# A change to a kernel

A Trainium2 kernel in raw Bass. Each change is traced through the code before it is run; then its result is given, and at the end why.

## The inputs

From the reference program:

~~~python
D_MODEL = 1024
BATCH = 1
SEQ = 512
DEPTH = 1
MEM_LEN = 256
A_HEADS = 4
A_QK_DIM = 64
A_V_DIM = 2 * A_QK_DIM
B_HEADS = 4
B_HEAD_DIM = 64
DILATED_PATTERNS = ((128, 1), (512, 4), (2048, 16))
DILATED_BLK = 128
C_HEADS = 4
C_HEAD_DIM = 64
IDX_HEADS = 8
IDX_DIM = 64
TOPK_MAX = 256
IN_SPLITS = (
    A_HEADS * 2 * A_QK_DIM,
    A_HEADS * 2 * A_QK_DIM,
    A_HEADS * A_V_DIM,
    B_HEADS * B_HEAD_DIM,
    B_HEADS * B_HEAD_DIM,
    B_HEADS * B_HEAD_DIM,
    C_HEADS * C_HEAD_DIM,
    C_HEADS * C_HEAD_DIM,
    C_HEADS * C_HEAD_DIM,
    IDX_HEADS * IDX_DIM,
    IDX_DIM,
    IDX_HEADS,
)
N_IN = 3656
MIX_WIDTH = A_HEADS * A_V_DIM + B_HEADS * B_HEAD_DIM + C_HEADS * C_HEAD_DIM
REL_BUCKETS = 32
REL_MAX_DIST = 2048
N_BIAS_HEADS = A_HEADS + B_HEADS + C_HEADS
MEM_HEADS = 4
MEM_HEAD_DIM = D_MODEL // MEM_HEADS
D_FF = 2816
CONV_WIDTH = 3
Q_BLK = 128
EPS = 1e-6
NEG = -1e30
DEPTH_2 = 2
RMS_EPS = 1e-6
MACARON_WEIGHT = 0.5
N_ODD = DEPTH_2 // 2
def setup_inputs(seed=0):
    out = dict(first_inputs(seed))
    for name, value in second_inputs(seed + 1).items():
        if name != "x":
            out[name + "_2"] = value
    return out
def setup_inputs(seed=0):
    import zlib
    import numpy as np
    out = dict(_drawn_inputs(seed))
    spreads = {}
    factors = {'lam_q1': 8.0,
     'norm_mem': 3.576,
     'pool_scale_2': 3.64,
     'mla_q_norm_g_2': 8.0,
     'mla_kv_norm_g_2': 8.0}
    for name, (base, spread) in spreads.items():
        noise = np.random.default_rng([zlib.crc32(name.encode()), seed]).standard_normal(out[name].shape)
        drawn = base * np.exp(spread * noise) if base else spread * noise
        out[name] = __import__('jax').numpy.asarray(drawn.astype(out[name].dtype))
    for name, factor in factors.items():
        out[name] = (out[name] * factor).astype(out[name].dtype)
    return out
~~~

## The kernel

This version passes the check below. Parts that the changes do not touch are left out, as marked.

~~~python
import math
from contextlib import ExitStack
import numpy as np
import concourse.bass as bass
from concourse import mybir
F32 = mybir.dt.float32
F32R = mybir.dt.float32r
ALU = mybir.AluOpType
ACT = mybir.ActivationFunctionType
AX_X = mybir.AxisListType.X
P = 128
D = 1024
DC = D // P
T = 512
QT = T // P
M = 256
# ... lines 17 to 29 left out
STREAM = [
    ("mixer", 32), ("mixer_out", 8), ("memory_kv", 16), ("memory_q", 8), ("memory_out", 8),
    ("conv_up", 2 * FC), ("conv_down", 3 * DC),
    ("ffn0_up", 2 * FC), ("ffn0_down", 3 * DC), ("pool_hyena", 16), ("pool_hyena_out", 8),
    ("ffn1_up", 2 * FC), ("ffn1_down", 3 * DC), ("ffn2_up", 2 * FC), ("ffn2_down", 3 * DC),
    ("mla_down", 4), ("mla_heads", 8), ("mla_out", 8), ("ffn3_up", 2 * FC), ("ffn3_down", 3 * DC),
]
PACKS, PACK_BASE = 0, {}
for _name, _n in STREAM:
    PACK_BASE[_name] = PACKS
    PACKS += _n
AHEAD = 3
OUTPUTS = [
    ("mixer", 32), ("mixer_out", 8), ("memory_kv", 16), ("memory_q", 8), ("memory_out", 8),
    ("conv_up", 2 * FC), ("conv_down", 8), ("ffn0_up", 2 * FC), ("ffn0_down", 8), ("pool_hyena", 16),
    ("pool_hyena_out", 8), ("ffn1_up", 2 * FC), ("ffn1_down", 8), ("ffn2_up", 2 * FC),
    ("ffn2_down", 8), ("mla_down", 4), ("mla_out", 8), ("ffn3_up", 2 * FC), ("ffn3_down", 8),
]
OUT_BASE, _o = {}, 0
for _name, _n in OUTPUTS:
    OUT_BASE[_name] = _o
    _o += _n
COLS = {}
_c = 0
for _name, _n in [
    ("norm_mix", 8), ("norm_mem", 8), ("norm_memkv", 8), ("norm_ffn", 8), ("norm_final", 8),
    ("norm_g", 48), ("final_norm_g", 8), ("subln", 1), ("q_norm", 2), ("kv_norm", 1), ("pool_scale", 4),
    ("conv_w", 3 * 2 * FC), ("conv_b", 2 * FC), ("hyena_w", 36), ("hyena_b", 12),
    ("filter_b", 3), ("filter_freq", 3), ("neg_time", 4), ("dft_weight", 1), ("nyquist", 4),
]:
    COLS[_name] = _c
    _c += _n
N_COLS = _c
COLS_OF_SET = [COLS["norm_mix"], COLS["norm_mem"], COLS["norm_ffn"], N_COLS] + \
    [COLS["norm_g"] + 8 * _n for _n in range(1, 6)] + [COLS["final_norm_g"]]
AQ, AK, BQ, BK, CQ, CK, IQ, IK, IW, AV, BV, CV = 0, 4, 8, 10, 12, 14, 16, 20, 21, 22, 26, 28
N_MIXER = 30
MIX_ORDER = [IQ, IQ + 1, IQ + 2, IQ + 3, IK, IW] + list(range(AV, N_MIXER)) + list(range(AQ, IQ)) + [30, 31]
MIX_VALUES = 6
IDX_FROM = 7
BIAS_FROM = 3
TURN_FROM = 19
TOP_FROM = 12
def top_rounds(n):
    return range(8 * (n - TOP_FROM) // 3, 8 * (n + 1 - TOP_FROM) // 3) if n >= TOP_FROM else range(0)
def value(i, step, const):
    return const if i is None else i * step + const
def every_other(t):
    at = 2 * P * (t % 2) + t // 2
    return slice(at, at + 2 * P - 1, 2)
MLA_ORDER = (2, 0, 1, 3)
# ... lines 81 to 86 stand in the diff
class Order:
    def __init__(self, engine, sem):
        self.engine, self.sem, self.n, self.i, self.per = engine, sem, 0, None, 0
    def __call__(self, ins):
        ins.then_inc(self.sem, 1)
        self.n += 1
        self.engine.wait_ge(self.sem, value(self.i, self.per, self.n))
    def loop(self, i, per):
        self.i, self.per, self.begin = i, per, self.n
    def end(self, times):
        assert self.n - self.begin == self.per, (self.n - self.begin, self.per)
        self.n, self.i = self.begin + times * self.per, None
def build_program(nc, A, out):
    ctx = ExitStack()
    def sem(name):
        return ctx.enter_context(nc.semaphore(name))
    def region(start):
        place = {"at": start}
        def put(name, shape, dt=F32):
            n = 4
            for s in shape[1:]:
                n *= s
            n = (n + 31) // 32 * 32
            t = nc.alloc_sbuf_tensor_at(name, shape, dt, offset=place["at"])
            place["at"] += n
            return t
        return put, place
    start = (nc.sbuf_base + 63) // 64 * 64
# ... lines 115 to 121 left out
    rstd = put("rstd", [P, T])
# ... lines 123 to 173 left out
    mem = put("mem", [P, DC, M])
    mem_hi = put("mem_hi", [P, DC, M], F32R)
    mem_lo = put("mem_lo", [P, DC, M], F32R)
    mem_sq = nc.alloc_sbuf_tensor_at("mem_sq", [P, DC, M], F32, offset=m2["at"])
    memv_f = put("memv_f", [P, DC, M])
    mem_k = put("mem_k", [P, DC, M])
    mem_v = put("mem_v", [P, 2, D])
    mem_q = put("mem_q", [P, DC, T])
    rstd_mem = put("rstd_mem", [P, M])
# ... lines 183 to 186 left out
    mprobs = put("mprobs", [P, 4, M])
# ... lines 188 to 291 left out
    ps = ctx.enter_context(nc.psum_tensor("ps", [P, 8, T], F32))
# ... lines 293 to 297 left out
    packs_used = sem("packs_used")
    outs_done = sem("outs_done")
# ... lines 300 to 303 left out
    chunk_ready = sem("chunk_ready")
# ... lines 305 to 345 left out
    mem_rooted = sem("mem_rooted")
# ... lines 347 to 350 left out
    memv_stored = sem("memv_stored")
# ... lines 352 to 436 left out
        def before(self, u):
            return max([0] + [v + 1 for v in range(u) if set(self.slots(v)) & set(self.slots(u))])
        def turned_at(self, s):
            return [u for u in range(self.units) if u + self.lag(u) == s]
        def heads_at(self, s, later):
            return [u // 4 for u in self.turned_at(s - later) if u % 4 == 3]
        def steps(self, later):
            return range(self.units + self.lag(self.units - 1) + later)
        def exps_before(self, u):
            return sum(self.maps(v) for v in range(u))
    att1 = Attend("mixer", 48, 1, lambda u: 2 if u < 16 else 1,
                  lambda u: [2 * (u % 2), 2 * (u % 2) + 1] if u < 16 else [u % 4],
                  lambda u: [2 * (u % 3), 2 * (u % 3) + 1] if u < 16 else [(u + 4) % 6], lambda u: 3)
    att2 = Attend("memory", 16, 2, lambda u: 1, lambda u: [(0, 1, STAT)[u % 3]], lambda u: [u % 4], lambda u: 3)
    def query_parts(n):
        source = raw[:, n % 2, :]
        slot = n % 4
        plain = source.rearrange("p (qh c x) -> p c qh x", c=2, x=P)[:, :, :, 0:64]
        parts = [(lambda w: w[:, slot, 0:4 * P].rearrange("p (c qh x) -> p c qh x", c=2, x=64), plain)]
        for side in range(2):
            for c in range(2):
                at = 4 * P + 2 * P * side + P * c
                turned = source.rearrange("p (q h c x) -> p c h q x", q=2, c=2, x=P)[:, c, :, :, 64 + 32 * side:96 + 32 * side]
                parts.append((lambda w, at=at: w[:, slot, at:at + P].rearrange("p (h q x) -> p h q x", h=2, q=2), turned))
        return parts
    block = ctx.enter_context(nc.Block())
    LIN = (lin_hi, lin_lo)
    @block.sync
# ... lines 465 to 474 stand in the diff
        def load(n, i):
            m = value(i, 4, n)
            if i is not None or n >= 2:
                sp.wait_ge(low_split, value(i, 4, n - 1))
            sp.dma_start(raw[:, n % 2, :], A["packs"][bass.ds(m, 1), :, :].rearrange("a p f -> p (a f)")
                         if i is not None else A["packs"][pack_at(n)]).then_inc(raw_arrived[n % 2], 16)
        load_x(0)
# ... lines 482 to 490 stand in the diff
            load(n, None)
        with sp.Fori(hyena // 4 - 4, mla // 4 - 8) as i:
            for n in range(32, 36):
                load(n, i)
        for n in range(mla, mla + 4):
            load(n, None)
        def load_heads(n, packs, columns):
            sp.wait_ge(low_split, n - 1)
            sp.dma_start(raw[:, n % 2, :].rearrange("p (s c) -> p s c", s=len(packs)),
                         A["packs"][heads + packs[0]:heads + packs[-1] + 1, :, columns].rearrange("s p c -> p s c")
                         ).then_inc(raw_arrived[n % 2], 16)
        heads = PACK_BASE["mla_heads"]
        load_heads(heads, range(8), slice(4 * P, 5 * P))
        load_heads(heads + 1, range(8), slice(5 * P, 6 * P))
        for g in range(4):
            load_heads(heads + 2 + g, range(2 * g, 2 * g + 2), slice(0, 4 * P))
        for n in (heads + 6, heads + 7):
            load(n, None)
        with sp.Fori(heads // 4 - 6, PACKS // 4 - 8) as i:
            for n in range(32, 36):
                load(n, i)
        for n in range(PACKS, PACKS + AHEAD):
            load(n, None)
        sp.wait_ge(stored, 16 * DC)
    @block.gpsimd
    def _(pool):
        def split_low(n, i):
            pool.wait_ge(high_split, value(i, 4, n + 1))
            pool.tensor_tensor(wlo[:, n % 4, :], raw[:, n % 2, :], whi[:, n % 4, :].bitcast(F32),
                               ALU.subtract).then_inc(low_split, 1)
        mixer_packs = PACK_BASE["mixer_out"]
        with pool.Fori(0, mixer_packs // 4) as i:
            for n in range(4):
                split_low(n, i)
        for n in range(mixer_packs, mixer_packs + AHEAD):
# ... lines 526 to 531 left out
        queries = PACK_BASE["mla_heads"] + 2
        times, rest = divmod(queries - mixer_packs - AHEAD, 4)
        with pool.Fori(0, times) as i:
            for n in range(4):
                split_low(mixer_packs + AHEAD + n, i)
# ... lines 537 to 544 left out
        times, rest = divmod(PACKS + AHEAD - queries - 4, 4)
        with pool.Fori(0, times) as i:
            for n in range(4):
                split_low(queries + 4 + n, i)
        for n in range(PACKS + AHEAD - rest, PACKS + AHEAD):
            split_low(n, None)
    @block.tensor
    def _(pe):
        def wait_bank(phase, i, step, j):
            n = OUT_BASE[phase] + j - 3
            if i is not None or n > 0:
                pe.wait_ge(outs_done, value(i, step, n))
        def pack(phase, i, per_body, j, target, rhs, chunk0=0, chunks=8, total=8, ready=None):
            hi, lo = rhs
            m = PACK_BASE[phase] + j
            pe.wait_ge(low_split, value(i, per_body, m + 1))
            for b in range(chunks):
                k = chunk0 + b
                if ready is not None:
                    pe.wait_ge(ready[0], ready[1] + k + 1)
                wh = whi[:, j % 4, b * P:(b + 1) * P]
                wl = wlo[:, j % 4, b * P:(b + 1) * P]
                pe.matmul(target, wh, hi[:, k, :], start=(k == 0), stop=False)
                pe.matmul(target, wh, lo[:, k, :], start=False, stop=False)
                mm = pe.matmul(target, wl, hi[:, k, :], start=False, stop=(k == total - 1))
            mm.then_inc(packs_used, 1)
        def stats(s):
            pe.wait_ge(squares_summed, 8 * (s + 1))
            if s:
                pe.wait_ge(root_ready, s)
            if s == 3:
                pe.wait_ge(both_sums, 1)
                pe.matmul(ps[:, 6, :], ones[:, :], sumsq[:, :], start=True, stop=True).then_inc(final_sums, 1)
            source = gained_sq if s == 3 else sumsq
            pe.matmul(ps[:, STAT, :], ones[:, :], source[:, :], start=True, stop=True).then_inc(stats_ready, 1)
        def project(phase, outputs, rhs, ready, s=None, n=T):
            for j in range(4):
                wait_bank(phase, None, 4, j)
                pack(phase, None, 4, j, ps[:, j, 0:n], rhs, ready=ready if j == 0 else None)
                if j == 0 and s is not None:
                    stats(s)
            if outputs > 4:
                with pe.Fori(1, outputs // 4) as i:
                    for j in range(4):
                        wait_bank(phase, i, 4, j)
                        pack(phase, i, 4, j, ps[:, j, 0:n], rhs)
        def project_out(phase, rhs, ready, packs_each=1, total=8):
            with pe.Fori(0, 2) as i:
                for j in range(4):
                    wait_bank(phase, i, 4, j)
                    for c in range(packs_each):
                        pack(phase, i, 4 * packs_each, packs_each * j + c, ps[:, j, :], rhs, chunk0=8 * c,
                             chunks=min(8, total - 8 * c), total=total, ready=ready if j == 0 else None)
# ... lines 598 to 618 left out
        def mixer_between(n):
            if n == IDX_FROM - 1:
                pe.wait_ge(outs_done, 6)
# ... lines 622 to 636 left out
            if 0 <= v < 8:
                pe.wait_ge(outs_done, MIX_VALUES + v + 1)
# ... lines 639 to 647 left out
        for n in range(N_MIXER):
            wait_bank("mixer", None, 4, n)
            pack("mixer", None, 4, n, ps[:, n % 4, :], LIN, ready=(chunk_ready, 0) if n == 0 else None)
            if n == 0:
                stats(0)
            mixer_between(n)
        for n in range(N_MIXER, 32):
            pe.wait_ge(low_split, n + 1)
            pe.wait_ge(packs_used, n)
            pe.sem_inc(packs_used, 1)
        pe.wait_ge(outs_done, 32)
# ... lines 659 to 676 left out
        def mixer_product(hd):
            pe.wait_ge(att1.turned_stored, 4 * (hd + 1))
            if hd:
                pe.wait_ge(att1.head_stored, hd)
            for j in range(QT):
                if hd < 4:
                    v, target = proj[:, AV + hd, j * P:(j + 1) * P], ps[:, 6, j * P:T]
                else:
                    h = hd % 4
                    tile = (BV if hd < 8 else CV) + h // 2
                    r = 64 * (h % 2)
                    v, target = proj[:, tile, j * P + r:j * P + r + 64], ps[r:r + 64, 6, j * P:T]
                mm = pe.matmul(target, v, probs_t[:, hd % 2, j, j * P:T], start=(j == 0), stop=(j == QT - 1))
            mm.then_inc(att1.head_done, 1)
        def mixer_extra(s):
            h = s - DIFF_SUMS
            if 0 <= h < HEADS:
                pe.wait_ge(diff_squares, h + 1)
                if h:
                    pe.wait_ge(diff_sums_read, h)
                pe.matmul(ps[:, STAT, :], ones[:, :], diff_sq[:, h, :], start=True, stop=True).then_inc(diff_sums, 1)
        attend(att1, mixer_scores, lambda u: (probs[att1.slots(u)[0]], u % 4 + 1), mixer_product, extra=mixer_extra)
        pe.wait_ge(att1.head_stored, 12)
        pe.wait_ge(diff_done, HEADS)
        project_out("mixer_out", (o_hi, o_lo), None)
        pe.wait_ge(mem_squares, 1)
        pe.wait_ge(root_ready, 1)
        for k in range(DC):
# ... lines 705 to 713 stand in the diff
            for c in range(2):
                for t in range(2):
                    mm = pe.transpose(ps[:, 4 + g % 2, t * M + c * P:t * M + (c + 1) * P],
                                      memv_f[:, 2 * g + c, t * P:(t + 1) * P], ident[:, :])
            mm.then_inc(memv_turned, 1)
        pe.wait_ge(outs_done, OUT_BASE["memory_out"])
        pe.wait_ge(memv_stored, 4)
        def memory_scores(u):
            h, qt = u // 4, u % 4
            if att2.bank_before(u):
                pe.wait_ge(att2.exp_ready, att2.bank_before(u))
            for c in range(2):
                mm = pe.matmul(ps[:, att2.banks(u)[0], 0:M], mem_q[:, 2 * h + c, qt * P:(qt + 1) * P], mem_k[:, 2 * h + c, :],
                               start=(c == 0), stop=(c == 1))
            mm.then_inc(att2.scores_ready, 1)
        def memory_product(h):
            pe.wait_ge(att2.turned_stored, 4 * (h + 1))
            for c in range(2):
                if h:
                    pe.wait_ge(out_ready, 2 * h - 1 + c)
                for j in range(2):
                    mm = pe.matmul(ps[:, 2 + c, :], mem_v[:, j, (2 * h + c) * P:(2 * h + c + 1) * P],
                                   mprobs_t[:, h % 2, j, :], start=(j == 0), stop=(j == 1))
                mm.then_inc(att2.head_done, 1)
        attend(att2, memory_scores, lambda u: (mprobs[:, u % 4, :], 2), memory_product)
        project_out("memory_out", (o2_hi, o2_lo), (out_ready, 0))
        def filter_layer(l):
            if l == 0:
# ... lines 742 to 747 left out
        def feed_forward(name, s, hidden_base, layer=None):
            project(name + "_up", 2 * FC, LIN, (chunk_ready, 8 * s), s=s)
# ... lines 750 to 757 left out
        pe.wait_ge(outs_done, OUT_BASE["pool_hyena"])
# ... lines 759 to 803 left out
        for j in range(4):
            wait_bank("pool_hyena", None, 4, j)
            pack("pool_hyena", None, 4, j, ps[:, j, :], LIN, ready=(chunk_ready, 32) if j == 0 else None)
            if j == 0:
                pe.wait_ge(spec_taken, 8)
                stats(4)
        with pe.Fori(1, 4) as i:
            for j in range(4):
                wait_bank("pool_hyena", i, 4, j)
                pack("pool_hyena", i, 4, j, ps[:, j, :], LIN)
# ... lines 814 to 828 left out
        def inverse(o, h):
            bank = 6 - 4 * h
            for ft in range(2):
                pe.wait_ge(y_ready, 4 * o + 2 * h + ft + 1)
                for part, wave in enumerate((cos_i, sin_i)):
                    first, last = ft == 0 and part == 0, ft == 1 and part == 1
                    for i in range(4):
                        target = ps[:, bank + i // 2, 256 * (i % 2):256 * (i % 2) + 256]
                        if o == 0:
                            odd, at = i // 2, 256 * (i % 2) + i // 2
                            mm = pe.matmul(target, wave[:, ft, at:at + 2 * P - 1:2], y_all[:, h, ft, part, odd, :],
                                           start=(first and i % 2 == 0), stop=(last and i % 2 == 1), skip_group_check=True)
                        else:
                            tile, odd = i // 2, i % 2
                            mm = pe.matmul(target, y_all[:, h, ft, part, odd, tile * P:(tile + 1) * P], wave[:, ft, odd:T:2],
                                           start=(first and i % 2 == 0), stop=(last and i % 2 == 1), skip_group_check=True)
# ... lines 845 to 854 left out
        pe.wait_ge(outs_done, OUT_BASE["pool_hyena_out"])
# ... lines 856 to 877 left out
        for j in range(4):
            wait_bank("mla_down", None, 4, j)
            pack("mla_down", None, 4, j, ps[:, j, :], LIN, ready=(chunk_ready, 56) if j == 0 else None)
            if j == 0:
                stats(7)
# ... lines 883 to 889 left out
        pe.wait_ge(outs_done, OUT_BASE["mla_out"])
        def three(target, weights, act, first=True, last=True, used=False):
            (wh, wl), (hi, lo) = weights, act
            mm = pe.matmul(target, wh, hi, start=first, stop=False)
            if used:
                mm.then_inc(packs_used, 1)
            pe.matmul(target, wh, lo, start=False, stop=False)
            return pe.matmul(target, wl, hi, start=False, stop=last)
# ... lines 898 to 903 left out
        heads = PACK_BASE["mla_heads"]
# ... lines 905 to 910 left out
        for n in range(8, 16):
            t, half = n % 8 // 2, n % 2
            target = up_bank(n)
            hi, lo = latent(2, slice(t * P, (t + 1) * P))
            wh, wl = [w[:, 1, half * T:(half + 1) * T] for w in (whi, wlo)]
            mm = pe.matmul(target, hi, wh, start=True, stop=False)
            if n == 8:
                mm.then_inc(packs_used, 1)
            pe.matmul(target, lo, wh, start=False, stop=False)
            pe.matmul(target, hi, wl, start=False, stop=True).then_inc(up_ready, 1)
        def up_block(m, target, blocks, used=False):
            for c in range(2):
                weights = [w[:, m % 4, blocks[c] * P:(blocks[c] + 1) * P] for w in (whi, wlo)]
                mm = three(target, weights, latent(c), c == 0, c == 1, used and c == 0)
# ... lines 925 to 936 left out
        def latent_scores(s):
# ... lines 938 to 941 left out
            for p in range(2):
# ... lines 943 to 948 left out
                if s == 0 and p == 0:
                    mm.then_inc(packs_used, 1)
# ... lines 951 to 975 left out
        for s in range(LAT_STEPS + 5):
            if s < LAT_STEPS:
                latent_scores(s)
            if s in (1, 2):
                pe.wait_ge(low_split, heads + 6 + s)
                pe.sem_inc(packs_used, 1)
# ... lines 982 to 991 left out
        stats(9)
    @block.scalar
    def _(act):
        order = Order(act, act_order)
        def split_high(n, i=None, per=4):
            act.wait_ge(raw_arrived[n % 2], value(i, 8 * per, 16 * (n // 2 + 1)))
            if i is not None or n >= 4:
                act.wait_ge(packs_used, value(i, per, n - 3))
            act.activation(whi[:, n % 4, :], raw[:, n % 2, :], ACT.Copy).then_inc(high_split, 1)
        def split_only(phase, packs):
            base = PACK_BASE[phase] + AHEAD
            with act.Fori(0, packs // 4) as i:
                for j in range(4):
                    split_high(base + j, i)
        def chunk(s, d, i, ready):
            c = 8 * s + d
            row = bass.ds(value(i, 4, d), 1)
            act.wait_ge(ready[0], value(i, 4, ready[1] + d + 1))
# ... lines 1010 to 1012 left out
            if s == 3:
                act.activation(gained_squares[:, d % 2, :], x[:, row, :].rearrange("p a t -> p (a t)"), ACT.Square,
                               scale=cols[:, bass.ds(value(i, 4, COLS["norm_final"] + d), 1)]).then_inc(gained_squared, 1)
            act.wait_ge(gain_applied, value(i, 4, c + 1))
            act.activation(lin_hi[:, row, :].rearrange("p a t -> p (a t)"), gained[:, d % 2, :], ACT.Copy).then_inc(chunk_high, 1)
        def root(s):
            act.wait_ge(stats_ready, s + 1)
            act.activation(rstd[:, :], ps[:, STAT, :], ACT.Sqrt, scale=1.0 / D,
                           bias=eps2_c if s == 3 else eps_c).then_inc(root_ready, 1)
            if s == 3:
                act.wait_ge(final_sums, 1)
                act.activation(scratch[:, 0, :], ps[:, 6, :], ACT.Sqrt, scale=1.0 / D, bias=eps_c).then_inc(final_rooted, 1)
        def project(phase, packs, s):
            base = PACK_BASE[phase] + AHEAD
            split_high(base)
            root(s)
            for j in range(1, 4):
                split_high(base + j)
            if packs > 4:
                with act.Fori(1, packs // 4) as i:
                    for j in range(4):
                        split_high(base + j, i)
        def residual(phase, s, packs_each=1):
            base = PACK_BASE[phase] + AHEAD
            with act.Fori(0, 2) as i:
                for j in range(4):
                    for c in range(packs_each):
                        split_high(base + packs_each * j + c, i, 4 * packs_each)
                    chunk(s, j, i, (outs_done, OUT_BASE[phase]))
# ... lines 1042 to 1052 left out
        def feed_forward(n, name, s, conv=False, layer=None):
            base, outs = PACK_BASE[name + "_up"] + AHEAD, OUT_BASE[name + "_up"]
            def up_step(i, g, first=False):
                split_high(base + 2 * g, i)
                if first:
                    root(s)
                split_high(base + 2 * g + 1, i)
                f = value(i, 2, g)
                if conv:
                    for side in range(2):
                        act.wait_ge(outs_done, value(i, 4, outs + 2 * g + 1 + side))
# ... lines 1064 to 1066 left out
                        act.activation(conved[:, 2 * g + side, :], padded[:, side, 2:2 + T], ACT.Identity,
                                       scale=cols[:, bass.ds(tile + (COLS["conv_w"] + 2 * 2 * FC), 1)],
                                       bias=cols[:, bass.ds(tile + COLS["conv_b"], 1)]).then_inc(conv_begun, 1)
                    act.wait_ge(conv_gate, value(i, 2, g + 1))
                    g_buf, h_buf = conved[:, 2 * g, :], conved[:, 2 * g + 1, :]
                else:
                    act.wait_ge(outs_done, value(i, 4, outs + 2 * g + 1))
# ... lines 1074 to 1076 left out
                act.activation(act_hi[:, bass.ds(f, 1), :].rearrange("p a t -> p (a t)"), h_buf, ACT.Copy).then_inc(hidden_high, 1)
            up_step(None, 0, first=True)
            up_step(None, 1)
            with act.Fori(1, FC // 2) as i:
# ... lines 1081 to 1094 left out
        for d in range(DC):
            chunk(0, d, None, (x_arrived[d // 2], 15 - d))
            if d in (1, 5, 7):
                split_high((d - 1) // 2 - d // 5)
        def load_table(hd):
            src = bass.AP(bias_scratch.tensor, hd * P * WIDTH + P - 1, [[WIDTH - 1, P], [1, T]])
            act.dma_start(table[:, hd % 2, :], src).then_inc(table_arrived[hd % 2], 16)
        for n in range(32):
            split_high(AHEAD + n)
            if n == 0:
                root(0)
# ... lines 1106 to 1129 left out
        def attend(A_, exps, store_to, outs, extra=None):
            for s in A_.steps(4):
                for u in A_.turned_at(s):
# ... lines 1133 to 1135 left out
                    target, blocks = store_to(u)
                    act.activation(target, ps[:, 4 + u % 2, 0:blocks * P].rearrange("p (b q) -> p b q", q=P),
# ... lines 1138 to 1155 left out
            if hd < 4:
                act.activation(diff_out[:, hd, :], ps[:, 6, :], ACT.Copy).then_inc(att1.head_stored, 1)
            else:
                r, chunk_ = 64 * (hd % 2), 4 + (hd - 4) // 2
                act.activation(o_hi[r:r + 64, chunk_, :], ps[r:r + 64, 6, :], ACT.Copy).then_inc(out_high, 1)
        def mixer_extra(s):
            h = s - DIFF_SUMS + 2
            if 0 <= h < HEADS:
                act.wait_ge(att1.head_stored, HEADS)
                act.activation(diff_sq[:, h, :], diff_out[:, h, :], ACT.Square).then_inc(diff_squares, 1)
            if s == DIFF_SCALED - 2:
                act.wait_ge(diff_sums_read, HEADS)
                order(act.activation(diff_root[:, :, :], diff_root[:, :, :], ACT.Ln))
            h = s - DIFF_SCALED + 1
            if 0 <= h < HEADS:
                act.activation(diff_root[:, h, :], diff_root[:, h, :], ACT.Exp, scale=-0.5).then_inc(diff_rooted, 1)
            h = s - DIFF_SCALED - 1
            if 0 <= h < HEADS:
                act.wait_ge(diff_scaled, h + 1)
                act.activation(o_hi[:, h, :], diff_out[:, h, :], ACT.Copy).then_inc(diff_high, 1)
        act.wait_ge(idx_added, 24)
        attend(att1, mixer_exps, lambda u: (probs_t[:, (u // 4) % 2, 0:u % 4 + 1, (u % 4) * P:(u % 4 + 1) * P], u % 4 + 1),
               mixer_outs, extra=mixer_extra)
        act.dma_start(mem[:, :, :], A["mem_t"]).then_inc(mem_arrived, 16)
        act.wait_ge(mem_arrived, 16)
        act.activation(mem_sq[:, :, :], mem[:, :, :], ACT.Square).then_inc(mem_squares, 1)
        act.wait_ge(mem_gained, DC)
        act.activation(mem_hi[:, :, :], mem[:, :, :], ACT.Copy).then_inc(mem_high, 1)
# ... lines 1184 to 1191 stand in the diff
                           ACT.Copy).then_inc(memv_stored, 1)
        def plain_exps(A_, buf, n):
            def exps(u):
                bank, b = A_.banks(u)[0], u % 4
                act.wait_ge(A_.max_ready, u + 1)
                if A_.before(u):
                    act.wait_ge(A_.turned, A_.before(u))
                act.activation(buf[:, b, :], ps[:, bank, 0:n], ACT.Exp, bias=negmax[:, b:b + 1],
                               accum_out=expsum[:, b:b + 1]).then_inc(A_.exp_ready, 1)
            return exps
        def memory_outs(h):
            for c in range(2):
                act.wait_ge(att2.head_done, 2 * h + c + 1)
                act.activation(o2_hi[:, 2 * h + c, :], ps[:, 2 + c, :], ACT.Copy).then_inc(out_high, 1)
        attend(att2, plain_exps(att2, mprobs, M),
               lambda u: (mprobs_t[:, (u // 4) % 2, :, (u % 4) * P:(u % 4 + 1) * P], 2), memory_outs)
        residual("memory_out", 2)
        for buf, name in [(zpos[:, :], "zpos"), (fw[0:33, 0, :], "fw1"), (fw[:, 1, :], "fw2"), (fw[:, 2, :], "fw3")]:
            act.dma_start(buf, A[name]).then_inc(mlp_arrived, 16)
        for half in range(2):
            for odd in range(2):
                act.dma_start(time_rows[64 * half:64 * (half + 1), 4 * odd:4 * odd + 4],
                              A["cols"][odd::2, COLS["neg_time"]:COLS["neg_time"] + 4]).then_inc(times_arrived, 16)
        feed_forward(0, "conv", 2, conv=True, layer=0)
        filter_layer(1)
        feed_forward(1, "ffn0", 3, layer=2)
        for wave, name in ((cos_f, "dcos"), (sin_f, "dsin")):
            for half in range(2):
# ... lines 1220 to 1259 left out
        base, outs = PACK_BASE["pool_hyena"] + AHEAD, OUT_BASE["pool_hyena"]
        n = 0
        for j in range(16):
            split_high(base + j)
            if j == 0:
                root(4)
# ... lines 1266 to 1270 left out
            if part != 2:
                at = HY_ORDER[j] - 4
                act.wait_ge(outs_done, outs + j + 1)
# ... lines 1274 to 1276 left out
        def turned_store(target, n0, bank):
            for c in range(4):
                act.wait_ge(hy_turned, n0 + c + 1)
                act.activation(target[:, :, c * P:(c + 1) * P], ps[:, bank + c, :].rearrange("p (t c) -> p t c", c=P),
# ... lines 1281 to 1313 left out
        base, outs, heads = PACK_BASE["mla_down"] + AHEAD, OUT_BASE["mla_down"], PACK_BASE["mla_heads"]
        def latent_square(j):
            k = MLA_ORDER[j]
            act.wait_ge(outs_done, outs + j + 1)
# ... lines 1318 to 1325 left out
        def split_queries(n):
            act.wait_ge(raw_arrived[n % 2], 16 * (n // 2 + 1))
            act.wait_ge(packs_used, n - 3)
# ... lines 1329 to 1332 left out
        split_high(base)
        root(7)
        split_high(heads)
        latent_square(0)
        split_high(heads + 1)
# ... lines 1338 to 1345 left out
        def up_store(n, target):
            act.wait_ge(up_ready, n + 1)
            act.activation(target, ps[:, n % 4, :], ACT.Copy).then_inc(up_stored, 1)
        for n in range(24):
# ... lines 1350 to 1357 left out
            elif n in (18, 20):
                split_high(heads + 6 + (n - 18) // 2)
# ... lines 1360 to 1377 left out
        for s in range(LAT_STEPS + 5):
# ... lines 1379 to 1392 left out
            if s in (1, 2, 3):
                split_high(PACK_BASE["mla_out"] + s - 1)
        residual("mla_out", 8)
        feed_forward(4, "ffn3", 8)
        root(9)
# ... lines 1398 to 1401 left out
    def _(dve):
        order = Order(dve, dve_order)
        def chunk(s, d, i, ready):
            c = 8 * s + d
            row = bass.ds(value(i, 4, d), 1)
            dve.wait_ge(ready[0], value(i, 4, ready[1] + d + 1))
            dve.tensor_scalar(gained[:, d % 2, :], x[:, row, :].rearrange("p a t -> p (a t)"),
                              cols[:, bass.ds(value(i, 4, COLS_OF_SET[s] + d), 1)], None, ALU.mult).then_inc(gain_applied, 1)
            dve.wait_ge(chunk_high, value(i, 4, c + 1))
            dve.tensor_tensor(lin_lo[:, row, :].rearrange("p a t -> p (a t)"), gained[:, d % 2, :],
                              lin_hi[:, row, :].rearrange("p a t -> p (a t)").bitcast(F32), ALU.subtract).then_inc(chunk_ready, 1)
# ... lines 1413 to 1419 left out
        def norm(s):
            dve.wait_ge(root_ready, s + 1)
            order(dve.reciprocal(rstd[:, :], rstd[:, :]))
            if s == 3:
                dve.wait_ge(final_sums, 1)
            order(dve.memset(sumsq[:, :], 0.0))
        def residual(phase, s, packs_each=1, factor=1.0):
            base, outs = PACK_BASE[phase], OUT_BASE[phase]
            with dve.Fori(0, 2) as i:
                order.loop(i, 4 if s == 3 else 0)
                for j in range(4):
                    row = bass.ds(value(i, 4, j), 1)
                    dve.wait_ge(packs_used, value(i, 4 * packs_each, base + packs_each * (j + 1)))
                    xc = x[:, row, :].rearrange("p a t -> p (a t)")
                    dve.scalar_tensor_tensor(out=xc, in0=ps[:, j, :], scalar=factor, in1=xc, op0=ALU.mult,
                                             op1=ALU.add).then_inc(outs_done, 1)
                    chunk(s, j, i, (outs_done, outs))
# ... lines 1437 to 1446 left out
        def feed_forward(n, name, s, conv=False, factor=0.5, layer=None):
            base, outs = PACK_BASE[name + "_up"], OUT_BASE[name + "_up"]
            norm(s)
# ... lines 1450 to 1456 left out
            def up_step(i, g):
                f = value(i, 2, g)
                for side in range(2):
                    dve.wait_ge(packs_used, value(i, 4, base + 2 * g + side + 1))
                    target = padded[:, side, 2:2 + T] if conv else (gate, up)[side][:, g, :]
                    dve.tensor_tensor(target, ps[:, 2 * g + side, :], rstd[:, :], ALU.mult).then_inc(outs_done, 1)
                done = value(i, 4, outs + 2 * g + 2)
                if conv:
                    dve.wait_ge(outs_done, done)
                    for side in range(2):
# ... lines 1467 to 1469 left out
                        order(dve.scalar_tensor_tensor(
                            out=acc, in0=padded[:, side, 1:1 + T], scalar=cols[:, bass.ds(tile + (COLS["conv_w"] + 2 * FC), 1)],
                            in1=acc, op0=ALU.mult, op1=ALU.add))
                        ins = dve.scalar_tensor_tensor(
                            out=acc, in0=padded[:, side, 0:T], scalar=cols[:, bass.ds(tile + COLS["conv_w"], 1)],
# ... lines 1475 to 1480 left out
                else:
                    dve.wait_ge(outs_done, done)
# ... lines 1483 to 1486 left out
                low = act_lo[:, bass.ds(f, 1), :].rearrange("p a t -> p (a t)")
                high = act_hi[:, bass.ds(f, 1), :].rearrange("p a t -> p (a t)").bitcast(F32)
# ... lines 1489 to 1491 left out
            with dve.Fori(0, FC // 2) as i:
# ... lines 1493 to 1519 left out
        norm(0)
# ... lines 1521 to 1549 left out
        for n in range(N_MIXER):
            dve.wait_ge(packs_used, n + 1)
            dve.tensor_tensor(proj[:, MIX_ORDER[n], :], ps[:, n % 4, :], rstd[:, :],
                              ALU.mult).then_inc(outs_done, 1 if n < N_MIXER - 1 else 3)
# ... lines 1554 to 1606 left out
            if hd < 4:
                return
            r, chunk_ = 64 * (hd % 2), 4 + (hd - 4) // 2
            dve.wait_ge(out_high, hd - 3)
            dve.tensor_tensor(o_lo[r:r + 64, chunk_, :], ps[r:r + 64, 6, :], o_hi[r:r + 64, chunk_, :].bitcast(F32),
                              ALU.subtract).then_inc(att1.head_stored, 1)
        def mixer_extra(s):
            h = s - DIFF_SUMS - 1
            if 0 <= h < HEADS:
                dve.wait_ge(diff_sums, h + 1)
                dve.tensor_scalar(diff_root[:, h, :], ps[:, STAT, :], 1.0 / P, EPS, ALU.mult, ALU.add).then_inc(diff_sums_read, 1)
            h = s - DIFF_SCALED
            if 0 <= h < HEADS:
                dve.wait_ge(diff_rooted, h + 1)
                dve.scalar_tensor_tensor(out=diff_out[:, h, :], in0=diff_out[:, h, :], scalar=small[:, 3:4],
                                         in1=diff_root[:, h, :], op0=ALU.mult, op1=ALU.mult).then_inc(diff_scaled, 1)
            h = s - DIFF_SCALED - 5
            if 0 <= h < HEADS:
                dve.wait_ge(diff_scaled, HEADS)
                dve.wait_ge(diff_high, h + 1)
                dve.tensor_tensor(o_lo[:, h, :], diff_out[:, h, :], o_hi[:, h, :].bitcast(F32), ALU.subtract).then_inc(diff_done, 1)
        attend(att1, mixer_scoring, mixer_norming, mixer_lows, extra=mixer_extra)
        dve.wait_ge(mem_squares, 1)
        for k in range(DC):
            dve.tensor_scalar(mem[:, k, :], mem[:, k, :], col("norm_memkv", k), None, ALU.mult).then_inc(mem_gained, 1)
        dve.wait_ge(mem_high, 1)
        dve.tensor_tensor(mem_lo[:, :, :], mem[:, :, :], mem_hi[:, :, :].bitcast(F32), ALU.subtract).then_inc(mem_ready, 1)
        residual("mixer_out", 1)
# ... lines 1635 to 1654 stand in the diff
                dve.wait_ge(A_.scores_ready, u + 1)
                dve.tensor_reduce(negmax[:, b:b + 1], ps[:, bank, 0:n], AX_X, ALU.max,
                                  negate=True).then_inc(A_.max_ready, 1)
            return scoring
        def plain_norming(A_, buf):
            def norming(u):
                b = u % 4
                dve.wait_ge(A_.exp_ready, u + 1)
                order(dve.reciprocal(invsum[:, b:b + 1], expsum[:, b:b + 1]))
                p = buf[:, b, :]
                dve.tensor_scalar(p, p, invsum[:, b:b + 1], None, ALU.mult).then_inc(A_.probs_ready, 1)
            return norming
        def memory_lows(h):
            for c in range(2):
                k = 2 * h + c
                dve.wait_ge(out_high, 8 + k + 1)
                dve.tensor_tensor(o2_lo[:, k, :], ps[:, 2 + c, :], o2_hi[:, k, :].bitcast(F32), ALU.subtract).then_inc(out_ready, 1)
        attend(att2, plain_scoring(att2, M), plain_norming(att2, mprobs), memory_lows)
        residual("memory_out", 2)
        feed_forward(0, "conv", 2, conv=True, factor=1.0, layer=0)
        dve.scalar_tensor_tensor(out=gained_sq[:, :], in0=sumsq[:, :], scalar=EPS, in1=gained_sq[:, :], op0=ALU.mult,
                                 op1=ALU.add).then_inc(both_sums, 1)
        filter_layer(1)
        feed_forward(1, "ffn0", 3, layer=2)
        for t in range(QT):
            for k, c in enumerate(FILT_ORDER):
                cut = slice(c * T, (c + 1) * T)
                target = filt[:, t % 2, cut]
# ... lines 1683 to 1688 left out
                ins = dve.tensor_tensor(target, ps[:, c, :], decayed[:, cut], ALU.mult)
# ... lines 1690 to 1733 left out
        norm(4)
# ... lines 1735 to 1739 left out
        base, outs = PACK_BASE["pool_hyena"], OUT_BASE["pool_hyena"]
        n = 0
        for j in range(16):
            part, c = j // 4, j % 4
            dve.wait_ge(packs_used, base + j + 1)
            if part == 2:
                if c == 0:
                    dve.wait_ge(pool_count_arrived, 16)
                dve.tensor_tensor(pool_in[:, 16:16 + T], ps[:, j % 4, :], rstd[:, :], ALU.mult).then_inc(outs_done, 1)
                dve.wait_ge(outs_done, outs + j + 1)
# ... lines 1750 to 1761 left out
            dve.tensor_tensor(window[:, n % 2, 1:1 + T], ps[:, j % 4, :], rstd[:, :], ALU.mult).then_inc(outs_done, 1)
            dve.wait_ge(outs_done, outs + j + 1)
# ... lines 1764 to 1840 left out
        norm(7)
        base = PACK_BASE["mla_down"]
        def latent_take(j):
            dve.wait_ge(packs_used, base + j + 1)
            dve.tensor_tensor(cq[:, MLA_ORDER[j], :], ps[:, j, :], rstd[:, :], ALU.mult).then_inc(outs_done, 1)
        def latent_norm(k, root, gain):
            dve.wait_ge(lat_rooted, 2 - root)
            dve.scalar_tensor_tensor(out=cq[:, k, :], in0=cq[:, k, :], scalar=gain, in1=cq_root[:, root, :], op0=ALU.mult,
# ... lines 1849 to 1858 left out
        dve.wait_ge(packs_used, base + 4)
        dve.tensor_tensor(roped[64:P, :], ps[64:P, 3, :], rstd[64:P, :], ALU.mult).then_inc(outs_done, 1)
# ... lines 1861 to 1864 left out
        dve.wait_ge(outs_done, OUT_BASE["mla_down"] + 4)
# ... lines 1866 to 1903 left out
        norm(9)
        for d in range(DC):
            dve.scalar_tensor_tensor(out=x[:, d, :], in0=x[:, d, :], scalar=col("final_norm_g", d), in1=rstd[:, :],
# ... lines 1907 to 1953 left out
def kernel(**inputs):
# ... lines 1955 to 1983 left out
    packs += [pairs, tiles(w["mla_w_o_2"][0])] + ffn(1, 1) + [np.zeros((AHEAD, P, D), f4)]
    packs = np.ascontiguousarray(np.concatenate(packs))
    assert packs.shape[0] == PACKS + AHEAD, packs.shape
# ... lines 1987 to 1995 left out
    arrays = {
# ... lines 1997 to 1999 left out
        "mem_t": np.ascontiguousarray(w["mem"][0].T.reshape(DC, P, M).transpose(1, 0, 2)),
# ... lines 2001 to 2019 left out
~~~

## The check

Each version is built for the chip and then run in the instruction-level simulator with its race detector on. The run must end, and the outputs must be finite and agree with the reference within bounds. A version can fail by a data race, a semaphore race, a deadlock, NaN or inf, wrong values, a read of memory that it has not written, or a refusal by the build. The simulator fills memory that was never written with NaN and refuses most reads of bytes that still belong to an earlier tile.

## Change 1, to the kernel above

~~~diff
--- before.py
+++ after.py
@@ -81,6 +81,8 @@
 HY_ORDER = list(range(12, 16)) + list(range(4, 8)) + list(range(4)) + list(range(8, 12))
 FILT_ORDER = (0, 2, 1, 3)
 LAT_STEPS = 16
+MEM_ORDER = [n for g in range(8) for n in (2 * g, 2 * g + 1, 16 + g)]
+FIRST_QUERY = 2
 DIFF_SUMS = 32
 DIFF_SCALED = DIFF_SUMS + 7
 TOP_AT = (0, 0, 2 * P, 5 * P)
@@ -465,10 +467,12 @@
     def _(sp):
         def load_x(q):
             sp.dma_start(x[:, 2 * q:2 * q + 2, :], A["x_t"][:, 2 * q:2 * q + 2, :]).then_inc(x_arrived[q], 16)
-        mla, hyena = PACK_BASE["mla_down"], PACK_BASE["pool_hyena"]
+        kv, mla, hyena = PACK_BASE["memory_kv"], PACK_BASE["mla_down"], PACK_BASE["pool_hyena"]
         def pack_at(n):
             if n < 32:
                 return MIX_ORDER[n]
+            if kv <= n < kv + 24:
+                return kv + MEM_ORDER[n - kv]
             if hyena <= n < hyena + 16:
                 return hyena + HY_ORDER[n - hyena]
             return mla + MLA_ORDER[n - mla] if mla <= n < mla + 4 else n
@@ -482,9 +486,9 @@
         load(0, None)
         for q in range(1, 4):
             load_x(q)
-        for n in range(1, 32):
+        for n in range(1, kv + 24):
             load(n, None)
-        with sp.Fori(0, hyena // 4 - 8) as i:
+        with sp.Fori(kv // 4 - 2, hyena // 4 - 8) as i:
             for n in range(32, 36):
                 load(n, i)
         for n in range(hyena, hyena + 16):
@@ -705,9 +709,16 @@
             mm = pe.matmul(ps[:, STAT, 0:M], ones[:, :], mem_sq[:, k, :], start=(k == 0), stop=(k == DC - 1))
         mm.then_inc(mem_sums, 1)
         pe.wait_ge(mem_ready, 1)
-        project("memory_kv", 16, (mem_hi, mem_lo), None, n=M)
-        pe.wait_ge(mem_rooted, 1)
-        project("memory_q", 8, LIN, (chunk_ready, 8), s=1)
+        for p in range(24):
+            wait_bank("memory_kv", None, 4, p)
+            if p == 1:
+                pe.wait_ge(mem_rooted, 1)
+            if MEM_ORDER[p] < 16:
+                pack("memory_kv", None, 4, p, ps[:, p % 4, 0:M], (mem_hi, mem_lo))
+            else:
+                pack("memory_kv", None, 4, p, ps[:, p % 4, :], LIN, ready=(chunk_ready, 8) if p == FIRST_QUERY else None)
+            if p == FIRST_QUERY:
+                stats(1)
         for g in range(4):
             if g >= 2:
                 pe.wait_ge(memv_stored, g - 1)
@@ -1184,8 +1195,10 @@
         residual("mixer_out", 1)
         act.wait_ge(mem_sums, 1)
         act.activation(rstd_mem[:, :], ps[:, STAT, 0:M], ACT.Sqrt, scale=1.0 / D, bias=eps_c).then_inc(mem_rooted, 1)
-        split_only("memory_kv", 16)
-        project("memory_q", 8, 1)
+        for p in range(24):
+            split_high(PACK_BASE["memory_kv"] + AHEAD + p)
+            if p == FIRST_QUERY:
+                root(1)
         for g in range(4):
             act.wait_ge(memv_turned, g + 1)
             act.activation(mem_v[:, :, 2 * g * P:2 * (g + 1) * P], ps[:, 4 + g % 2, :].rearrange("p (t c) -> p t c", t=2),
@@ -1635,20 +1648,17 @@
         dve.wait_ge(mem_rooted, 1)
         order(dve.reciprocal(rstd_mem[:, :], rstd_mem[:, :]))
         base = PACK_BASE["memory_kv"]
-        for target, first in ((mem_k, 0), (memv_f, 8)):
-            with dve.Fori(0, 2) as i:
-                for j in range(4):
-                    dve.wait_ge(packs_used, value(i, 4, base + first + j + 1))
-                    dve.tensor_tensor(target[:, bass.ds(value(i, 4, j), 1), :].rearrange("p a t -> p (a t)"), ps[:, j, 0:M],
-                                      rstd_mem[:, :], ALU.mult).then_inc(outs_done, 1)
-        norm(1)
-        base = PACK_BASE["memory_q"]
-        with dve.Fori(0, 2) as i:
-            for j in range(4):
-                dve.wait_ge(packs_used, value(i, 4, base + j + 1))
-                dve.scalar_tensor_tensor(out=mem_q[:, bass.ds(value(i, 4, j), 1), :].rearrange("p a t -> p (a t)"),
-                                         in0=ps[:, j, :], scalar=1.0 / 16, in1=rstd[:, :], op0=ALU.mult,
-                                         op1=ALU.mult).then_inc(outs_done, 1)
+        for p in range(24):
+            n = MEM_ORDER[p]
+            dve.wait_ge(packs_used, base + p + 1)
+            if n < 16:
+                target = (mem_k, memv_f)[n // 8][:, n % 8, :]
+                dve.tensor_tensor(target, ps[:, p % 4, 0:M], rstd_mem[:, :], ALU.mult).then_inc(outs_done, 1)
+            else:
+                if p == FIRST_QUERY:
+                    norm(1)
+                dve.scalar_tensor_tensor(out=mem_q[:, n - 16, :], in0=ps[:, p % 4, :], scalar=1.0 / 16, in1=rstd[:, :],
+                                         op0=ALU.mult, op1=ALU.mult).then_inc(outs_done, 1)
         def plain_scoring(A_, n):
             def scoring(u):
                 bank, b = A_.banks(u)[0], u % 4
~~~

### Trace

1. Hunks, in order.
 - Constants: `MEM_ORDER` (24 entries, 0, 1, 16, 2, 3, 17, ..., 14, 15, 23) and `FIRST_QUERY = 2`.
 - Sync, `pack_at`: DRAM packs for stream positions kv..kv+23 are permuted (raw slots, raw_arrived).
 - Sync, loops: unrolled loads run to kv+24, and the Fori begins at kv//4-2.
 - PE: two `project` calls become one loop of 24 over banks 0-3, with `mem_rooted` waited at p=1 and `stats(1)` at p=2.
 - ScalarE: 24 unrolled `split_high` calls, with `root(1)` after p=2.
 - VectorE: 24 unrolled outputs to mem_k, memv_f and mem_q, with `norm(1)` at p=2; outs_done, packs_used, rstd, rstd_mem.

2. Bases. From STREAM: mixer 0, mixer_out 32, memory_kv 40, memory_q 56, memory_out 64. OUT_BASE has the same values. So kv=40 and memory_q starts at kv+16, which fits `MEM_ORDER[2]=16`. The list is a permutation of 0..23, so each pack is loaded once.

3. Do the sync loops cover each position once? `range(1, kv + 24)` gives 1..63. The Fori starts at 40//4-2=8, and 8*4+32=64. FC comes from an unprinted line, but the upper bound of the Fori is unchanged. The first looped load waits low_split >= 8*4+31=63, which frees the raw slot of pack 62. An unrolled load such as n=45 waits low_split >= 44, so pack 43 has left raw[1]. No gap and no overlap.

4. Weight slots. ScalarE at p splits n=43+p and waits packs_used >= 40+p, so pack 39+p, the former holder of slot n%4, has been consumed. PE reads slot p%4 for pack 40+p, and 40%4=0. First p=0: slot 0. Middle p=12: pack 52, slot 0. Last p=23: pack 63, slot 3; ScalarE splits 66 after packs_used 63. The following residual starts at 64+3=67. The counts join.

5. PSUM banks. `wait_bank("memory_kv", None, 4, p)` waits outs_done >= 37+p. At p=0 that is 37, so mixer_out output 4 (bank 0) has been taken. At p=4 it is 41, so output p=0 is done. At p=23 it is 60, so output p=19 is done. VectorE reads bank p%4 after packs_used >= 41+p, which is attached to the last matmul. Each bank is free before it is rewritten.

6. Is the STAT bank overwritten before the memory root is read? The memory sums lie in STAT until ScalarE's Sqrt increments mem_rooted. PE waits `mem_rooted, 1` at p=1, and `stats(1)` follows pack 2. That order holds. The chunk_ready wait (8+k+1) moves to p=2, which is the first LIN read; packs 0 and 1 read only mem_hi and mem_lo, after mem_ready.

7. Can p=1 or p=2 lock up? mem_rooted needs ScalarE to finish `residual("mixer_out", 1)`, which splits 35..42 and needs packs_used up to 39; all of those are used before mem_sums. Pack 2 needs low_split 43, and pack 42 is the last split of that residual. ScalarE then splits 43, 44 and 45 (packs_used 42, met after p=1) and reaches root(1), which waits stats_ready 2 from PE after p=2. VectorE at p=2 waits packs_used 43, then root_ready 2. PE at p=3 needs low_split 44 and outs_done 40, both obtainable. At p=6 it needs outs_done 43, which follows norm(1). No cycle.

8. rstd and order counts. For p=0 and p=1 VectorE reads only rstd_mem, made safe by `order(dve.reciprocal(...))`. rstd is first read after norm(1), whose two instructions each wait on dve_order. The removed Foris carried no order increments, so the count stays right. Operands are the former ones with static indices.

9. Waits that went with the removed blocks: who orders the memv_f writes before the transposes? After the loop PE has `for g in range(4): if g >= 2: pe.wait_ge(memv_stored, g - 1)`, and then directly the transposes of `memv_f[:, 2 * g + c, ...]`. The explicit `pe.wait_ge(outs_done, OUT_BASE["memory_out"])` stands only after them. Formerly the values were outputs 48..55, and the final memory_q wait_bank asked outs_done >= 56+7-3=60, which covered all of them.

10. The same now. Chunk k of memv_f is MEM_ORDER value 8+k. Chunks 0,1 are at p=12,13; 2,3 at 15,16; 4,5 at 18,19; 6,7 at 21,22. The last outs_done wait, 60 at p=23, proves outputs p=0..19. That covers g=0, 1 and 2 (g=2 exactly). For g=3, chunks 6 and 7 complete with outs_done 62 and 63, which PE has not waited for.

11. Could another chain supply that order? g=3 waits memv_stored >= 2, from ScalarE after memv_turned 2, which is PE's own increment. ScalarE's earlier waits in this stretch are raw_arrived and packs_used (to 63), neither tied to VectorE's outputs 21 and 22. Pass p=23 waits low_split 64, from GpSimd after high_split 64; again no VectorE. stats(1) and root(1) happened at p=2. VectorE's write of chunk 7 waits packs_used 63 and may still be pending while PE runs pack 63 and the transposes. The Trainium skill's overview states that engines are parallel and meet only through semaphores, so PE's 24 matmuls of pack 63 are only a likely delay, not an order.

12. Remaining places. mem_k and mem_q are read after outs_done 64, so they are covered. STAT reuse by memory_scores follows the same wait, which comes after VectorE saw root_ready 2. Transposes use banks 4 and 5, separate from 0-3.

13. Weighing. Streams, slots, banks, STAT and liveness hold. One fault remains: PE's g=3 transposes read memv_f chunks 6 and 7 with no semaphore path from the VectorE writes at p=21 and p=22. The values would probably be in time, and a race report is expected rather than NaN or wrong numbers.

Verdict before the run: it fails with a data race (chance of passing: 6 in 100).

### Result

The version failed with a data race.

~~~text
RaceCondition: Single-core race (core 0)
READ(memv_f_85) without proper synchronization with prior op WRITE(memv_f_85) which is DVE instruction #519, but this READ is only synchronized with DVE instructions through #517.
Prior Instruction I-12158 : DVE TensorTensor wait:S[packs_used]>=62 out=[dt.float32@memv_f_85_set+1536:[[2048, 128], [1, 256]]] in=[dt.float32@ps_set+512:[[4096, 128], [1, 256]], dt.float32@rstd_mem_89_set:[[256, 128], [1, 256]]] op=AluOpType.mult  update:S[outs_done]++1
Current Instruction I-2754 :  PE Matmult wait:S[memv_stored]>=2 out=[dt.float32@ps_set+2560:[[4096, 128], [1, 128]]] in=[dt.float32@ident_53_set:[[128, 128], [1, 128]], dt.float32@memv_f_85_set+1536:[[2048, 128], [1, 128]]] start_tensor_calc=True stop_tensor_calc=True is_transpose=True tile_size=(128, 128) tile_position=(0, 0) 
~~~

## Trying a fix

Step 10 found this fault. The write #519, with `packs_used` >= 62 and offset 1536, is chunk 6 at p=21. The PE read stands behind `memv_stored` >= 2, at g=3. Step 10's `outs_done` 60 reaches only p=19, which is #517. The transposes need `outs_done` 63.

~~~diff
--- before.py
+++ after.py
@@ -723,4 +723,5 @@
             if g >= 2:
                 pe.wait_ge(memv_stored, g - 1)
+            pe.wait_ge(outs_done, OUT_BASE["memory_kv"] + 3 * g + 14)
             for c in range(2):
                 for t in range(2):
~~~

The value chunks of group g end at p=13+3g, so PE now waits for `outs_done` 54, 57, 60 and 63, which covers chunks 6 and 7. VectorE reaches 63 after `packs_used` 63, which PE has already raised, so no cycle arises. Increments, space and slots stay as they were. The remaining risk is a second fault that the race report hid, likely in left-out lines, and it weighs little. Chance of passing: 93 in 100.

The patched version passed the check.

The run confirms the new order, in the simulator and not on a chip. The patch cures the fault: PE holds the g=3 transposes until chunks 6 and 7 are written. Only the bound 63 is new; 54, 57 and 60 are already met by the p=23 bank wait of 60, so those three add nothing. Little permitted is given up: the g=3 transposes read the last two value outputs (those with c=0 only chunk 6, so only they could rightly start one output earlier), and the wait does not ask for the query output at p=23. The interleaving stays whole.

## Why change 1 failed

The rule is the one in the Trainium skill's overview: engines run in parallel and meet only through semaphores, and unsynchronised access to the same memory is a real hazard. Before the change the values were outputs 48 to 55, so the last `memory_q` bank wait, 60, covered them by accident of position. A chip is exposed too; pack 63's 24 matmuls make stale data unlikely, but order nothing (not run).

The trace in hindsight. The forecast was right. Steps 9 to 11 decided it: the bound of 60 against the needed 62 and 63, then the elimination of `memv_stored`, `low_split` and ScalarE's waits as another path. The message names chunk 6. Chunk 7, which step 10 also names, is the same fault one output later, and the patched version covers it with the same g=3 wait. Its passing run supports the closures in steps 3 to 8 on slots, banks, STAT and liveness in the simulator. The step 13 expectation that values would usually be in time remains not run.

To carry over. When a loop that produces outputs is reordered or interleaved, recompute which output the consumer's last counting wait proves, and compare it with the new position of the last output that each later read needs. A bank-reuse wait that proves only the output four back (p=19 at p=23) may have been the only order.
